# A change to a kernel

A Trainium2 kernel in raw Bass. Each change is traced through the code before it is run; then its result is given, and at the end why.

## The inputs

From the reference program:

~~~python
D_MODEL = 1024
BATCH = 1
SEQ = 512
DEPTH = 2
HEAD_DIM = 64
GROUP_HEADS = 4
GROUP_WIDTH = GROUP_HEADS * HEAD_DIM
N_GROUPS = 4
MIX_WIDTH = N_GROUPS * GROUP_WIDTH
BLOCK = 128
NEG_INF = -1e30
FOX_H = GROUP_HEADS
FOX_BIAS_INIT = 3.0
MLA_H = GROUP_HEADS
MLA_Q_RANK = D_MODEL // 4
MLA_KV_RANK = D_MODEL // 8
MLA_NOPE = HEAD_DIM
MLA_ROPE = HEAD_DIM // 2
MLA_V = HEAD_DIM
ROPE_THETA = 10000.0
SB_H = GROUP_HEADS
SWA_H = GROUP_HEADS
SWA_KV_H = 2
WINDOW = 128
D_FF = ((8 * D_MODEL + 767) // 768) * 256
ALPHA = (2.0 * DEPTH) ** 0.25
BETA = (8.0 * DEPTH) ** -0.25
SPLIT_SIZES = (
    FOX_H * HEAD_DIM, FOX_H * HEAD_DIM, FOX_H * HEAD_DIM, FOX_H,
    MLA_Q_RANK, MLA_KV_RANK, MLA_ROPE,
    SB_H * HEAD_DIM, SB_H * HEAD_DIM, SB_H * HEAD_DIM,
    SWA_H * HEAD_DIM, SWA_KV_H * HEAD_DIM, SWA_KV_H * HEAD_DIM,
)
IN_WIDTH = sum(SPLIT_SIZES)
MIX_WIDTH_2 = D_MODEL
DA_WIDTH = MIX_WIDTH_2 // 2
SC_WIDTH = MIX_WIDTH_2 // 4
DA_HEAD_DIM = 64
Q_BLOCK = 128
def setup_inputs(seed=0):
    out = dict(first_inputs(seed))
    for name, value in second_inputs(seed + 1).items():
        if name != "x":
            out[name + "_2"] = value
    return out
def setup_inputs(seed=0):
    import zlib
    import numpy as np
    out = dict(_drawn_inputs(seed))
    spreads = {}
    factors = {'fox_b_f': 26.392,
     'mla_g_q': 8.0,
     'mla_g_kv': 4.183,
     'swa_sinks': 3.68,
     'mix_g': 2.832,
     'ffn1_norm_2': 4.28,
     'lam_k1_2': 5.857,
     'lam_k2_2': 8.0,
     'subln_gain_2': 20.45,
     'lru_conv_b_2': 13.626,
     'lru_ba_2': 170.939,
     'lru_bx_2': 64.0,
     'ffn2_norm_2': 6.345,
     'final_norm_2': 21.102,
     'mix_norm_2': 3.077,
     'lru_wa_2': 3.109}
    for name, (base, spread) in spreads.items():
        noise = np.random.default_rng([zlib.crc32(name.encode()), seed]).standard_normal(out[name].shape)
        drawn = base * np.exp(spread * noise) if base else spread * noise
        out[name] = __import__('jax').numpy.asarray(drawn.astype(out[name].dtype))
    for name, factor in factors.items():
        out[name] = (out[name] * factor).astype(out[name].dtype)
    return out
~~~

## The kernel

This version passes the check below. Parts that the changes do not touch are left out, as marked.

~~~python
from contextlib import ExitStack, contextmanager
import math
import numpy as np
import concourse.bass as bass
from concourse import mybir
F32 = mybir.dt.float32
F32R = mybir.dt.float32r
ALU = mybir.AluOpType
ACT = mybir.ActivationFunctionType
AX = mybir.AxisListType
P = 128
D = 1024
S = 512
DEPTH = 2
HD = 64
DC = D // P
# ... lines 17 to 20 left out
ALPHA = (2.0 * DEPTH) ** 0.25
ROPE = 32
BUCKETS = 32
SLOTS = 4
# ... lines 25 to 30 left out
UNITS = DEPTH * (B1_UNITS + B2_UNITS)
# ... lines 32 to 37 left out
LAYERS = ("layer1", "layer2")
# ... lines 39 to 52 left out
    first = LN_HALVED[tag]
    return [(c, None) for c in range(first)] + [(c, s) for s in range(2) for c in range(first, DC)]
def ln_key(tag, c, s, *name):
    return (*(name or LN_SOURCE[tag]), c) + (() if c < LN_HALVED[tag] else (s,))
def ln_cut(s):
# ... lines 58 to 65 stand in the diff
FILLERS = ((("sq", 0), 0, 3), (("sk", 0), 3, 6), (("sq", 1), 6, 8), (("sk", 1), 8, 10), (("sv", 0), 10, 12),
           (("sv", 1), 12, 14), (("sv", 2), 14, 16), (("sv", 3), 16, 18), ("wk", 18, 20), (("wq", 0), 20, 22),
           (("wq", 1), 22, 25))
BEFORE_SINKS = {(tag, h, i) for n, (tag, p, i) in enumerate(STREAM[:-2]) if STREAM[n + 2][0] == "swa" for h in PAIRS[tag][p]}
LAST_STICK = 3 * GROUP_ITEMS - 1
# ... lines 71 to 84 left out
    for key, begin, end in DIFF_FILLERS:
# ... lines 86 to 90 left out
    return next((key for key, _, end in DIFF_FILLERS if end == n), None)
def head_ending_at(n):
    return DIFF_ITEMS[n][0] if 0 <= n < len(DIFF_ITEMS) and DIFF_ITEMS[n][1] == TT - 1 else None
def item_at(n):
    return STREAM[n] if 0 <= n < len(STREAM) else None
def pair_ending_at(n):
    item = item_at(n)
# ... lines 98 to 103 left out
    for key, begin, end in FILLERS:
# ... lines 105 to 109 left out
    return next((key for key, _, end in FILLERS if end == n), None)
# ... lines 111 to 113 left out
def t5_parts(bank):
    out = []
    for m in range(8):
        lo, hi = max(m * T5W, bank * S), min((m + 1) * T5W, (bank + 1) * S)
        if lo < hi:
            out.append((m, lo - bank * S, slice(lo - m * T5W, hi - m * T5W)))
    return out
class Counts:
# ... lines 122 to 126 left out
    def laps(self, layer):
        for l in range(DEPTH):
# ... lines 129 to 132 left out
    def within(self, layer, l):
        kept, self.lap = self.lap, (layer, l)
        yield
        self.lap = kept
# ... lines 137 to 146 left out
class Signal:
    def __init__(self, counts, sem, name, credit=0):
        self.counts, self.sem, self.name, self.credit = counts, sem, name, credit
# ... lines 150 to 153 left out
    def leave(self, name, rounds):
# ... lines 155 to 157 left out
        for key in mine:
# ... lines 159 to 161 left out
        self.counts.found[self.name] = self.events
    def here(self, key):
        return (*self.counts.lap, key) if self.counts.lap else key
    def find(self, key):
        known = self.counts.known[self.name]
        if self.here(key) in known:
            return self.here(key)
        return key if key in known else next(k for k in ((layer, DEPTH - 1, key) for layer in LAYERS) if k in known)
    def done(self, key, n=1):
        key = self.here(key)
        assert key not in self.events, (self.name, key)
        self.total += n
        self.events[key] = [self.total, {}]
        self.open[-1].append(key)
        self.counts.found[self.name] = self.events
        return self.sem, n
    def number(self, key, rounds=None):
        known = self.counts.known
        return self.count(self.find(key), rounds) if known else 1
    def count(self, found, rounds=None):
        value, loops = self.counts.known[self.name][found]
        here = {name: i for name, _, i in self.counts.loops}
# ... lines 184 to 186 left out
    def after(self, key, rounds=None):
        return self.sem, self.number(key, rounds)
    def before(self, key):
        return self.sem, self.number(key) - self.credit
    def carried(self, first, again):
        if not self.counts.known:
            return self.sem, 1
        layer, l = self.counts.lap
        return self.sem, self.count((layer, l - 1, again)) if l else self.number(first)
    def slot(self, key, depth):
        if not self.counts.known:
            return 0
        value, loops = self.counts.known[self.name][self.find(key)]
        assert all(each % depth == 0 for each, _ in loops.values()), (self.name, key, loops)
        return (value - self.credit - 1) % depth
def build(nc, t, known):
    counts = Counts(known)
    loop = counts.loop
    with ExitStack() as ctx:
# ... lines 206 to 210 left out
        counts.signals = []
        def signal(name, credit=0):
            s = Signal(counts, ctx.enter_context(nc.semaphore(name)), name, credit)
            counts.signals.append(s)
# ... lines 215 to 240 left out
        xn_hi, xn_lo = overlay(("xn_hi", [P, DC, S], F32R), ("xn_lo", [P, DC, S], F32R))
# ... lines 242 to 296 left out
        x_in = [signal(f"x_in{c}") for c in range(DC)]
# ... lines 298 to 304 left out
        w_split = signal("w_split", SLOTS)
        w_used = signal("w_used", SLOTS)
        half_used = signal("half_used", SLOTS)
# ... lines 308 to 321 left out
        x_lo = signal("x_lo")
# ... lines 323 to 338 left out
            return (end_read if c < 2 else v_read).after(("wout", c))
        block = ctx.enter_context(nc.Block())
        @block.sync
        def _(sp):
            for kind, n in HEAD:
# ... lines 344 to 349 stand in the diff
                sp.dma_start(dest, t[name]).then_inc(*rel_in.done(name, 16))
            for name, dest in (("ident", ident[:, :]), ("mask", work[:, 0, 0:P]), ("strict", work[:, 0, P:2 * P])):
                sp.dma_start(dest, t[name]).then_inc(*const_in.done(name, 16))
            with loop(sp, "stream", UNITS // SLOTS - 1) as i:
                for u in range(SLOTS):
                    sp.wait_ge(*w_split.before(("unit", u)))
                    sp.dma_start(raw[:, u, :], t["w_stream"][i + 1, u]
                                 ).then_inc(*raw_in[u].done("unit", 16))
            for s, cut in enumerate(HALVES):
                for c in range(0, DC, 2):
                    sp.wait_ge(*scaled.after(("final", c + 1, s)))
                    sp.dma_start(t["out"][:, c:c + 2, cut], resid[:, c:c + 2, cut]).then_inc(*out_done.done(("out", c, s), 16))
            sp.wait_ge(*out_done.after(("out", DC - 2, 1)))
        @block.gpsimd
        def _(pool):
# ... lines 365 to 370 left out
            with loop(pool, "stream", UNITS // SLOTS - 1):
                for u in range(SLOTS):
                    pool.wait_ge(*raw_in[u].after("unit"))
                    for n, (left, cut) in enumerate(((half_used, slice(0, UNIT // 2)), (w_used, slice(UNIT // 2, UNIT)))):
                        pool.wait_ge(left.sem, w_split.before(("unit", u))[1])
                        pool.tensor_tensor(zero[:, 1:2], zero[:, 0:1], zero[:, 0:1], ALU.add)
                        pool.tensor_copy(w_hi[:, u, cut], raw[:, u, cut]).then_inc(*hi_split.done(("unit", u, n)))
                        pool.wait_ge(*hi_split.after(("unit", u, n)))
                        ins = pool.tensor_tensor(w_lo[:, u, cut], raw[:, u, cut], w_hi[:, u, cut].bitcast(F32), ALU.subtract)
                    ins.then_inc(*w_split.done(("unit", u)))
        @block.tensor
        def _(pe):
            def a_bank(key):
# ... lines 384 to 388 left out
            def s_banks(keys):
                pe.wait_ge(*s_read.before(keys[-1]))
                return [bank_s[s_read.slot(key, 4)] for key in keys]
            def unit(key):
                pe.wait_ge(w_split.sem, w_used.number(key))
                return w_used.slot(key, SLOTS)
            def mm3(out, lhs_hi, lhs_lo, rhs_hi, rhs_lo, first, last):
                pe.matmul(out, lhs_hi, rhs_hi, start=first, stop=False)
                pe.matmul(out, lhs_hi, rhs_lo, start=False, stop=False)
                return pe.matmul(out, lhs_lo, rhs_hi, start=False, stop=last)
            def w_tile(u, k, n=P):
                return w_hi[:, u, k * n:(k + 1) * n], w_lo[:, u, k * n:(k + 1) * n]
            def project(key, bank, wait=None, hi=xn_hi, lo=xn_lo, inside={}):
                u = unit(key)
                b = bank(key)
                for c in range(DC):
                    if wait:
                        pe.wait_ge(*wait(c))
                    if c in inside:
                        inside[c]()
                    mm = mm3(b[:, :], *w_tile(u, c), hi[:, c, :], lo[:, c, :], c == 0, c == DC - 1)
                    if c == DC // 2 - 1:
                        mm.then_inc(*half_used.done(key))
                mm.then_inc(*w_used.done(key))
            def is_split(tag):
                return lambda c: x_lo.after((tag, c))
            def project_rows(tag, n_units, cols):
                per = DC // n_units
                banks = []
                for n in range(n_units):
                    u = unit((tag, "unit", n))
                    for tile in range(TT):
                        if n == 0:
                            banks.append((v_bank if tile % 2 else a_bank)((tag, tile)))
                        cut = slice(tile * P, (tile + 1) * P)
                        for k in range(per):
                            c = n * per + k
                            mm = mm3(banks[tile][:, 0:cols], xn_hi[:, c, cut], xn_lo[:, c, cut],
                                     *w_tile(u, k, cols), c == 0, c == DC - 1)
                            if tile == TT - 1 and k == per // 2 - 1:
                                mm.then_inc(*half_used.done((tag, "unit", n)))
                        if n == n_units - 1 and tile < TT - 1:
                            mm.then_inc(*sums.done((tag, tile)))
                    mm.then_inc(*w_used.done((tag, "unit", n)))
            def token_sums(key, source, n=0, bank=stat_bank):
                for tile in range(TT):
                    mm = pe.matmul(bank[:, n + tile:n + tile + 1], source[:, tile * P:(tile + 1) * P],
# ... lines 436 to 442 left out
            def spread(tag, groups=1):
                pe.wait_ge(*factor_ready.after(tag))
                for g in range(groups):
                    to_rows(bank_s[g], g * TT).then_inc(*sums.done((tag, "spread", g)))
# ... lines 447 to 449 left out
            def early_sums(tag, ready, source):
                pe.wait_ge(*ready)
                token_sums((tag, "sum"), source, 0, a_bank(tag))
# ... lines 453 to 456 left out
            def ln_stats(tag, s):
# ... lines 458 to 464 left out
                for n, sources in enumerate((of_sums, of_squares)):
                    for _, ready in sources:
                        pe.wait_ge(*ready)
                    for t in range(2):
                        column = bank_s[0][:, 4 * s + 2 * n + t:4 * s + 2 * n + t + 1]
                        tile = slice((2 * s + t) * P, (2 * s + t + 1) * P)
                        for k, (source, _) in enumerate(sources):
# ... lines 472 to 474 left out
            def ln_spread(tag, s):
                for n, name in enumerate(("rstd", "offset")):
                    pe.wait_ge(*factor_ready.after((tag, name, s)))
                    to_rows(factor_banks(s)[n][:, HALVES[1]], 16 * s + 10 + 2 * n, 2).then_inc(*sums.done((tag, name, s)))
            def out_chunks(bank, c, ks):
                u = w_used.slot(("wo", c), SLOTS)
                for k in ks:
                    if c == 0 or k < OUTS_IN_STREAM:
                        pe.wait_ge(*x_lo.after(("mixnorm", k)))
                    mm = mm3(bank[:, :], *w_tile(u, k), xn_hi[:, k, :], xn_lo[:, k, :], k == 0, k == DC - 1)
                    if k == DC // 2 - 1:
                        mm.then_inc(*half_used.done(("wo", c)))
                return mm
            def project_out(tag):
                banks = [v_bank(("wo", 0)), None, out_in_scores]
                def chunks(c, ks):
                    return out_chunks(banks[c], c, ks)
                unit(("wo", 0))
                chunks(0, range(0, 4))
                early_sums("swa", added.after(("swa", "squares")), group_squares[:, 0, :])
                unit(("wo", 1))
                banks[1] = v_bank(("wo", 1))
# ... lines 497 to 503 left out
                for c in range(OPEN_OUTS, DC - 2):
                    u = unit(("wo", c))
                    b = v_bank(("wo", c))
                    for k in range(DC):
                        if c == OPEN_OUTS and k == 4:
                            ln_shift_sum(tag)
                        mm = mm3(b[:, :], *w_tile(u, k), xn_hi[:, k, :], xn_lo[:, k, :], k == 0, k == DC - 1)
                        if k == DC // 2 - 1:
                            mm.then_inc(*half_used.done(("wo", c)))
                    mm.then_inc(*w_used.done(("wo", c)))
                used = [unit(("wo", c)) for c in (DC - 2, DC - 1)]
                for s, cut in enumerate(HALVES):
                    for c, u in zip((DC - 2, DC - 1), used):
                        b = v_bank(("wo", c, s))
                        for k in range(DC):
# ... lines 519 to 522 left out
                            mm = mm3(b[:, cut], *w_tile(u, k), xn_hi[:, k, cut], xn_lo[:, k, cut], k == 0, k == DC - 1)
                            if s == 1 and k == DC // 2 - 1:
                                mm.then_inc(*half_used.done(("wo", c)))
                        mm.then_inc(*(w_used.done(("wo", c)) if s else sums.done(("wo", c, s))))
            FIRST_HIDDEN = ((("gate0", 0), a_bank), (("up0", 0), v_bank), (("gate0", 1), a_bank), (("up0", 1), v_bank))
            def project_halves(tag, keys, wait, stats, spread_factors):
                units, banks = {}, {}
                def chunk(n, c, s):
                    key, bank = keys[n]
                    if n == 0:
                        pe.wait_ge(*wait(c, s))
                    if key not in units:
                        units[key], banks[key] = unit(key), bank(key)
                    cut = HALVES[s]
                    mm = mm3(banks[key][:, cut], *w_tile(units[key], c), xn_hi[:, c, cut], xn_lo[:, c, cut], c == 0, c == DC - 1)
                    if s == 1 and c == DC // 2 - 1:
                        mm.then_inc(*half_used.done(key))
# ... lines 540 to 547 left out
                        chunk(*piece, 0)
                for at in range(DC + LN_LAG):
                    for first, c in ((0, at), (2, at - LN_LAG)):
                        if 0 <= c < DC:
                            chunk(first, c, 1)
# ... lines 553 to 572 stand in the diff
                    if tile // 2 in opened:
                        pe.matmul(column, work[:, 2, rows], ones[:, 0:1], start=True, stop=False, skip_group_check=True)
                    if tile // 2 in closed:
                        mm = pe.matmul(column, work[:, (DC - 1) % 2, rows], ones[:, 0:1], start=False, stop=True,
                                       skip_group_check=True)
                mm.then_inc(*sums.done(("final", "sum", s)))
            def final_spread(s):
                pe.wait_ge(*factor_ready.after(("final", s)))
                to_rows(final_factor(s), 32 + 2 * s, 2).then_inc(*sums.done(("final", "spread", s)))
            def down(tag, norm=None, done=1):
                for c in range(DC):
                    halves = HALVES if norm and c == DC - 1 else (slice(0, S),)
                    for s, cut in enumerate(halves):
                        key = (tag, "down", c, s) if len(halves) > 1 else (tag, "down", c)
                        b = v_bank(key)
                        for f in range(FC):
                            i = c * FC + f
                            if i % 8 == 0 and s == 0:
                                unit((tag, "wd", i // 8))
                            u = w_used.slot((tag, "wd", i // 8), SLOTS)
                            if c == 0 and f < 2 * done:
                                pe.wait_ge(*x_lo.after((tag, f"h{f // 2}", f % 2)))
                            elif c == 0:
                                pe.wait_ge(*x_lo.after((tag, "h", f % 2), f // 2 - done))
                            mm = mm3(b[:, cut], *w_tile(u, i % 8), h_hi[:, f, cut], h_lo[:, f, cut], f == 0, f == FC - 1)
                            if s == len(halves) - 1 and (i % 8 == 3 and f < FC - 1 or i % 8 == 4 and f == 0):
                                mm.then_inc(*half_used.done((tag, "wd", i // 8)))
# ... lines 600 to 615 left out
            def ffn_rest(tag, done=1):
                with loop(pe, tag, FC // 2 - done):
                    for k in range(2):
                        project((tag, "gate", k), a_bank)
                        project((tag, "up", k), v_bank)
            def ffn(tag, split, stats, norm=None):
                project((tag, "gate0", 0), a_bank, split)
                project((tag, "up0", 0), v_bank, inside={3: lambda: square_sums(*stats)})
                project((tag, "gate0", 1), a_bank, inside={2: lambda: spread(stats[0])})
                project((tag, "up0", 1), v_bank)
                ffn_rest(tag)
                down(tag, norm)
            def ffn_halves(tag):
                def first_sums():
                    with counts.within("layer1", DEPTH - 1):
                        ready = added.after(("first", DC - 1, 1))
# ... lines 632 to 640 stand in the diff
            def bias_table():
                pe.wait_ge(*rel_in.after("bucket_of"))
                pe.wait_ge(*dve_step.after("rel_lo"))
                rows = slice(0, BUCKETS + 1)
                for n in range(6):
                    b = bank_s[n] if n < 4 else a_bank(("t5", n))
# ... lines 647 to 651 left out
            def late_half(tag, layer, l):
                def stats():
                    with counts.within(layer, l):
                        ln_stats(tag, 1)
                def spread_factors():
                    with counts.within(layer, l):
                        ln_spread(tag, 1)
                return stats, spread_factors
            def turn(key, source, n):
                pe.wait_ge(*probs_ready.after(key))
                b = a_bank(key)
# ... lines 663 to 668 left out
            def pair_values(tag, p):
# ... lines 670 to 677 left out
                for i in range(TT):
                    for j in range(first_block(tag, i), i + 1):
                        for k, h in enumerate(PAIRS[tag][p]):
# ... lines 681 to 715 left out
            def sv_chunks(tile, chunks):
                first = w_used.slot(("sv", "unit", 0), SLOTS)
# ... lines 718 to 720 left out
                for c in chunks:
                    if tile == 0 and c in (0, 2, 5):
                        unit(("sv", "unit", (0, 2, 5).index(c)))
                    cols = slice(c * 384, (c + 1) * 384)
                    mm = mm3(filler_bank[("sv", tile)][:, 0:384], xn_hi[:, c, cut], xn_lo[:, c, cut],
                             rows_hi[:, cols], rows_lo[:, cols], c == 0, c == DC - 1)
                    if tile == TT - 1 and c in (1, 3, 6):
                        mm.then_inc(*half_used.done(("sv", "unit", (1, 3, 6).index(c))))
                    if tile == TT - 1 and c in (2, 5, 7):
                        mm.then_inc(*w_used.done(("sv", "unit", (2, 5, 7).index(c))))
                    elif c == DC - 1:
                        mm.then_inc(*sums.done(("sv", tile)))
            def filler(n):
# ... lines 734 to 741 left out
                u = unit(key) if 0 in chunks else w_used.slot(key, SLOTS)
                for c in chunks:
                    mm = mm3(filler_bank[key][:, :], *w_tile(u, c), xn_hi[:, c, :], xn_lo[:, c, :], c == 0, c == DC - 1)
                    if c == DC // 2 - 1:
                        mm.then_inc(*half_used.done(key))
# ... lines 747 to 768 left out
            def attention():
                scores = dict(fox=fox_scores, mla=mla_scores, stick=stick_scores, swa=swa_scores)
                for n in range(len(STREAM) + TURN_LAG + 1):
                    if item_at(n):
                        tag, p, i = item_at(n)
# ... lines 774 to 780 left out
                    if n == len(STREAM):
                        unit(("wo", 2))
# ... lines 783 to 785 left out
                    if pair_ending_at(n - TURN_LAG - 1):
                        pair_values(*pair_ending_at(n - TURN_LAG - 1))
                    filler(n)
                    m = n - TURN_LAG
                    if item_at(m):
                        tag, p, i = item_at(m)
                        for k, h in enumerate(PAIRS[tag][p]):
# ... lines 793 to 796 left out
            def diff():
                def scores(item):
# ... lines 799 to 801 left out
                    banks = s_banks([("diff", h, i, m) for m in range(2)])
# ... lines 803 to 819 left out
                def filler(n):
# ... lines 821 to 826 left out
                    for c in chunks:
                        mm = mm3(filler_bank[key][:, :], *w_tile(u, c), xn_hi[:, c, :], xn_lo[:, c, :], c == 0, c == DC - 1)
                        if c == DC // 2 - 1:
                            mm.then_inc(*half_used.done(key))
                    if DC - 1 in chunks:
                        mm.then_inc(*w_used.done(key))
                banks = {}
                def end_chunks(c, ks):
                    u = w_used.slot(("wout", c), SLOTS)
                    for k in ks:
                        if c == 0:
                            pe.wait_ge(*x_lo.after(("subln", k)))
                        mm = mm3(banks[c][:, :], *w_tile(u, END_ORDER.index(k)), mix_hi[:, k, :], mix_lo_of(k),
                                 k == END_ORDER[0], k == END_ORDER[-1])
                        if k == END_ORDER[DC // 2 - 1]:
                            mm.then_inc(*half_used.done(("wout", c)))
# ... lines 843 to 895 left out
                for c in range(OPEN_ENDS, DC):
                    u = unit(("wout", c))
                    b = v_bank(("wout", c))
                    for k in range(DC):
                        mm = mm3(b[:, :], *w_tile(u, k), mix_hi[:, k, :], mix_lo_of(k), k == 0, k == DC - 1)
                        if k == DC // 2 - 1:
                            mm.then_inc(*half_used.done(("wout", c)))
                    mm.then_inc(*w_used.done(("wout", c)))
            pe.sem_inc(w_used.sem, SLOTS)
            pe.sem_inc(half_used.sem, SLOTS)
            pe.wait_ge(*fills.after("ones"))
            for l in counts.laps("layer1"):
# ... lines 908 to 925 left out
                for c in range(2):
                    pe.wait_ge(*x_lo.after(("lat", c)))
                for n in range(4):
                    b = v_bank(("uq", n))
                    for c in range(2):
                        mm = mm3(b[:, :], *w_tile(u, c * TT + n), lat_hi[:, c, :], lat_lo[:, c, :], c == 0, c == 1)
                        if n == 3 and c == 0:
                            mm.then_inc(*half_used.done("uq"))
                    mm.then_inc(*(sums.done(("uq", n)) if n < 3 else w_used.done("uq")))
                u = unit("ukv")
                pe.wait_ge(*x_lo.after(("lat", 2)))
                for p in range(2):
                    b = a_bank(("uk", p))
                    mm3(b[:, :], *w_tile(u, p), lat_hi[:, 2, :], lat_lo[:, 2, :], True, True).then_inc(*sums.done(("uk", p)))
                if l == 0:
                    pe.wait_ge(*dve_step.after(("t5", 3)))
                for n, tiles in enumerate(UV_TILES):
                    b = latent_rows_bank(n)
                    for k, tile in enumerate(tiles):
# ... lines 945 to 947 left out
                        if n == 0 and k == 0:
                            mm.then_inc(*half_used.done("ukv"))
# ... lines 950 to 996 left out
        def _(act):
            def a_bank(key):
# ... lines 999 to 1007 left out
            def copy_bank(key, ready, out, rows=slice(0, P), n=S, func=ACT.Copy, **kw):
                act.wait_ge(*ready.after(key))
                act.activation(out, a_bank(key)[rows, 0:n], func, **kw).then_inc(*a_read.done(key))
# ... lines 1011 to 1019 left out
            def keep_sums(key, g):
                act.wait_ge(*sums.after((key, "sum")))
                act.activation(small[:, g * TT:(g + 1) * TT], a_bank(key)[:, 0:TT], ACT.Copy).then_inc(*a_read.done(key))
            def gained(tag, column, ready):
                for c in range(DC):
                    ready(c)
                    act.activation(xn_hi[:, c, :], resid[:, c, :], ACT.Copy, scale=par2[:, column + c:column + c + 1]
# ... lines 1027 to 1030 left out
            def final_norm():
# ... lines 1032 to 1038 left out
                for s, cut in enumerate(HALVES):
# ... lines 1040 to 1044 left out
            def first_square(c, s):
                act.wait_ge(*affine.after(("ln2", c, s)))
                if s == 0 and c >= 2:
                    act.wait_ge(*added.after(("first", max(c - 2, 1), 0)))
                if s == 1 and c >= 4:
                    act.wait_ge(*added.after(("first", max(c - 4, 1), 1)))
                square(("first", c, s), resid[:, c, HALVES[s]], first_place(c, s))
            def norm_ln(tag, columns, last=False):
# ... lines 1053 to 1064 left out
                def apply(s, at):
                    cut = HALVES[s]
                    for c in range(DC):
# ... lines 1068 to 1070 left out
                        act.activation(xn_hi[:, c, cut], resid[:, c, cut], ACT.Identity, scale=hi_gain, bias=hi_bias
# ... lines 1072 to 1086 left out
                if last:
                    for c in range(FIRST_EARLY):
                        first_square(c, 0)
                apply(1, {})
                if last:
                    for c in range(FIRST_EARLY, DC):
                        first_square(c, 0)
                act.wait_ge(*affine.after((tag, DC - 1, 1)))
            def ffn(tag):
                def hidden(k, at, gate, up, h):
                    act.wait_ge(*w_used.after((tag, gate, k)))
                    act.activation(work[:, k, :], a_bank((tag, gate, k))[:, :], ACT.Silu
# ... lines 1099 to 1107 left out
            def ffn_scaled(tag, stats, done=1):
                def leave_bank(key):
                    act.wait_ge(*w_used.after(key))
                    act.activation(work[:, key[2], :], a_bank(key)[:, :], ACT.Copy).then_inc(*a_read.done(key))
# ... lines 1112 to 1126 left out
            def write_sink(key, n, k):
                _, p, i = item_at(n)
# ... lines 1129 to 1138 left out
            def keep_turned(n):
# ... lines 1140 to 1144 left out
                act.activation(probs2_t[:, h % 2, turned_at(i):turned_at(i) + i + 1, :],
                               a_bank(key)[:, 0:(i + 1) * P].rearrange("p (j q) -> p j q", q=P), ACT.Copy
                               ).then_inc(*a_read.done(key))
            heads = [(h, i) for h in range(4) for i in range(TT)]
            def keep_pair(m):
                tag, p, i = item_at(m)
# ... lines 1151 to 1153 left out
                for k, h in enumerate(PAIRS[tag][p]):
                    act.wait_ge(*turned.after((tag, h, i)))
                    act.activation(probs_t[:, k, turned_at(i) + lo:turned_at(i) + i + 1, :],
                                   a_bank((tag, h, i))[:, 0:n * P].rearrange("p (j q) -> p j q", q=P), ACT.Copy
                                   ).then_inc(*a_read.done((tag, h, i)))
            def stick_item(n):
                tag, p, i = item_at(n)
                w = (i + 1) * P
                for k, h in enumerate(PAIRS["stick"][p]):
# ... lines 1163 to 1167 left out
                    if item_at(n - 2)[0] == "stick":
                        _, q, j = item_at(n - 2)
# ... lines 1170 to 1174 left out
            def softmax_item(n):
                tag, p, i = item_at(n)
                width = min(i + 1, 2) * P + 1 if tag == "swa" else (i + 1) * P
                for k, h in enumerate(PAIRS[tag][p]):
                    exp_item((tag, h, i), probs[:, (2 * n + k) % 8, :], width, 2 * (n % GROUP_ITEMS) + k)
                    if (tag, h, i) in BEFORE_SINKS:
                        write_sink((tag, h, i), n + 2, k)
            def attention():
                act.wait_ge(*w_used.after("ukv"))
                act.wait_ge(*x_lo.after(("lat", 2)))
                act.wait_ge(*v_read.after(("uq", 3)))
# ... lines 1186 to 1196 stand in the diff
                    if group_at(n, 4) == "stick":
                        group_square("stick", range(1, 2))
                    if group_at(n, 5):
                        keep_sums(group_at(n, 5), GROUPS.index(group_at(n, 5)))
                    if n == APPLY_STEP + 1:
# ... lines 1202 to 1222 left out
            for n in range(2):
                act.dma_start(resid[:, n, :], t["x"][n]).then_inc(*x_in[n].done("x", 16))
            act.wait_ge(*fills.after("eps"))
            act.activation(small[:, 31:32], zero[:, 0:1], ACT.Copy).then_inc(*act_step.done("copy_table"))
            for n in range(2, X_ON_ACT):
                act.dma_start(resid[:, n, :], t["x"][n]).then_inc(*x_in[n].done("x", 16))
            for kind, n in HEAD:
                if kind == "x":
                    act.wait_ge(*x_in[n].after("x"))
# ... lines 1232 to 1240 left out
            for l in counts.laps("layer1"):
# ... lines 1242 to 1285 left out
                for p in range(2):
                    act.wait_ge(*sums.after(("uk", p)))
                    act.activation(mla_k[0:HD, 2 * p, :], a_bank(("uk", p))[0:HD, :], ACT.Copy)
                    copy_bank(("uk", p), sums, mla_k[0:HD, 2 * p + 1, :], rows=slice(HD, P))
                for n, tiles in enumerate(UV_TILES):
# ... lines 1291 to 1298 left out
                keep_sums("swa", 3)
                mix_root(3, 1)
                mix_hi_of(3)
                norm_ln("ln1", ("ln1_g", "ln1_b"))
                ffn("ffn")
                norm_ln("ln2", ("ln2_g", "ln2_b"), l == DEPTH - 1)
# ... lines 1305 to 1315 stand in the diff
                root("rms2", 1)
                act.dma_start(lru_w[:, :, :], t["lru_w"][l]).then_inc(*lru_in.done("lru_w", 16))
                t5 = da_v[:, :, :].rearrange("p t c -> p (t c)").rearrange("p (m k) -> p m k", k=256)
                act.dma_start(t5, t["t5_skewed"]).then_inc(*par_in.done("tables2", 16))
                for n in range(2):
# ... lines 1321 to 1391 left out
                act.wait_ge(*x_lo.after(("rms3", DC - 1)))
# ... lines 1393 to 1395 left out
                if l < DEPTH - 1:
# ... lines 1397 to 1400 left out
        def _(dve):
# ... lines 1402 to 1406 left out
            def split_lo(tag, c, source, hi=xn_hi, lo=xn_lo):
                dve.wait_ge(*x_hi.after((tag, c)))
                dve.tensor_tensor(lo[:, c, :], source, hi[:, c, :].bitcast(F32), ALU.subtract
                                  ).then_inc(*x_lo.done((tag, c)))
            def split_lo_half(tag, c, s):
                dve.wait_ge(*x_hi.after((tag, c, s)))
                dve.tensor_tensor(xn_lo[:, c, HALVES[s]], resid[:, c, HALVES[s]], xn_hi[:, c, HALVES[s]].bitcast(F32),
                                  ALU.subtract).then_inc(*x_lo.done((tag, c, s)))
# ... lines 1415 to 1423 left out
            def apply_norm(tag, groups, per, source, par, hi, lo):
                total = groups * per
                for c in range(total + 1):
                    if c < total:
                        g, last = c // per, c % per == per - 1
                        if c % per == 0:
                            dve.wait_ge(*sums.after((tag, "spread", g)))
                        if c >= 4:
                            dve.wait_ge(*x_lo.after((tag, c - 4)))
# ... lines 1433 to 1446 left out
            def factor(tag):
                dve.wait_ge(*sums.after((tag, "sum")))
                inverse_root(tag, 1, D, 1e-6)
                dve.wait_ge(*sums.after((tag, "spread", 0)))
                step(dve.tensor_copy(scale_by[:, :], bank_s[0][:, :]), (tag, "factor"))
            def gained_lo(tag, column, c):
                dve.wait_ge(*x_hi.after((tag, c)))
                dve.scalar_tensor_tensor(out=xn_lo[:, c, :], in0=resid[:, c, :], scalar=par2[:, column + c:column + c + 1],
                                         in1=xn_hi[:, c, :].bitcast(F32), op0=ALU.mult, op1=ALU.subtract
                                         ).then_inc(*x_lo.done((tag, c)))
# ... lines 1457 to 1462 left out
            def first_add(c, s):
                dve.wait_ge(*squared.after(("first", c, s)))
                if c > 1:
                    dve.wait_ge(*added.after(("first", c - 1, s)))
                dve.tensor_tensor(ln_sum[:, HALVES[s]], first_place(0, s) if c == 1 else ln_sum[:, HALVES[s]],
                                  first_place(c, s), ALU.add).then_inc(*added.done(("first", c, s)))
            def norm_ln(tag, ready, last=False):
# ... lines 1470 to 1515 left out
                def split_lo_gained(c, s):
                    dve.wait_ge(*x_hi.after((tag, c, s)))
                    dve.scalar_tensor_tensor(out=xn_lo[:, c, HALVES[s]], in0=resid[:, c, HALVES[s]],
                                             scalar=col(par2, C2, "ffn1", c), in1=xn_hi[:, c, HALVES[s]].bitcast(F32),
                                             op0=ALU.mult, op1=ALU.subtract).then_inc(*x_lo.done((tag, c, s)))
# ... lines 1521 to 1593 left out
            def hidden_lo(tag, k, at, h):
                dve.wait_ge(*x_hi.after((tag, h, k)))
                dve.tensor_tensor(h_lo[:, at, :], work[:, 2 + k:3 + k, :], h_hi[:, at, :].bitcast(F32),
                                  ALU.subtract).then_inc(*x_lo.done((tag, h, k)))
# ... lines 1598 to 1628 left out
            def final_norm():
# ... lines 1630 to 1636 left out
                for s, cut in enumerate(HALVES):
# ... lines 1638 to 1646 left out
                    dve.wait_ge(*sums.after(("final", "spread", s)))
# ... lines 1648 to 1689 left out
            def keep_filler(key):
                if key[0] == "sv":
                    tile = key[1]
                    dve.wait_ge(*(sums.after(key) if tile < TT - 1 else w_used.after(("sv", "unit", 2))))
# ... lines 1694 to 1702 left out
            def attention():
                for n in range(len(STREAM) + TURN_LAG + 2):
# ... lines 1705 to 1708 left out
                    if item_at(n - 1):
                        (break_stick if item_at(n - 1)[0] == "stick" else normalize)(n - 1)
# ... lines 1711 to 1730 left out
                    late = 3 if pair_ending_at(n - TURN_LAG - 3) == ("swa", 0) else 2
                    ended = pair_ending_at(n - TURN_LAG - late)
# ... lines 1733 to 1745 left out
            def mix_apply_chunk(c):
# ... lines 1747 to 1750 left out
                if c >= 4:
                    dve.wait_ge(*x_lo.after(("mixnorm", c - 4)))
# ... lines 1753 to 1768 left out
            for kind, n in HEAD:
# ... lines 1770 to 1790 left out
            for l in counts.laps("layer1"):
# ... lines 1792 to 1831 left out
                for n, column in enumerate((C1["g_q"], C1["g_q"] + 1, C1["g_kv"])):
                    dve.wait_ge(*sums.after(("lat", "spread", n // 2)))
# ... lines 1834 to 1842 left out
                for tile in (1, 3):
                    dve.wait_ge(*(sums.after(("fv", 1)) if tile == 1 else w_used.after(("fv", "unit", 1))))
# ... lines 1845 to 1863 left out
                mix_lo_group(3)
                norm_ln("ln1", lambda c, s: sums.after(("wo", c, s)) if s == 0 else w_used.after(("wo", c)))
                ffn("ffn")
                if l == DEPTH - 1:
                    dve.wait_ge(*par2_in.after("first"))
# ... lines 1869 to 1879 stand in the diff
                for m, (q, k) in enumerate((("lq1", "lk1"), ("lq2", "lk2"))):
                    ins = dve.tensor_tensor(small[0:HD, 64 + m:65 + m], par2[0:HD, C2[q]:C2[q] + 1],
                                            par2[0:HD, C2[k]:C2[k] + 1], ALU.mult)
                ins.then_inc(*dve_step.done("lam_products"))
                factor("rms2")
# ... lines 1885 to 1914 left out
                for k in (11, 9, 7, 5, 3):
                    step(dve.scalar_tensor_tensor(out=p, in0=p, scalar=1.0 / k, in1=s2, op0=ALU.add, op1=ALU.mult), ("sp", k))
# ... lines 1917 to 1973 left out
                def late_lo(c):
                    dve.wait_ge(*x_hi.after(("subln", c)))
                    dve.tensor_tensor(mix_lo_of(c), mix2[:, c, :], mix_hi[:, c, :].bitcast(F32), ALU.subtract
                                      ).then_inc(*x_lo.done(("subln", c)))
# ... lines 1978 to 1991 left out
                def head_lo(h):
                    dve.wait_ge(*x_hi.after(("subln", h)))
                    dve.tensor_tensor(mix_lo_of(h), work[:, h, :], mix_hi[:, h, :].bitcast(F32), ALU.subtract
                                      ).then_inc(*x_lo.done(("subln", h)))
# ... lines 1996 to 1998 left out
                def keep_value_rows(tile):
                    dve.wait_ge(*(sums.after(("v2", 1)) if tile == 1 else w_used.after(("v2", "unit", 3))))
# ... lines 2001 to 2211 left out
~~~

## The check

Each version is built for the chip and then run in the instruction-level simulator with its race detector on. The run must end, and the outputs must be finite and agree with the reference within bounds. A version can fail by a data race, a semaphore race, a deadlock, NaN or inf, wrong values, a read of memory that it has not written, or a refusal by the build. The simulator fills memory that was never written with NaN and refuses most reads of bytes that still belong to an earlier tile.

## Change 1, to the kernel above

~~~diff
--- before.py
+++ after.py
@@ -58,8 +58,9 @@
     return slice(0, S) if s is None else HALVES[s]
 PAIRS = dict(fox=((0, 1), (2, 3)), mla=((0, 1), (2, 3)), stick=((0, 1), (2, 3)), swa=((0, 2), (1, 3)))
 TURN_LAG = 2
-HEAD = (("w", 0), ("x", 0), ("x", 1), ("w", 1), ("x", 2), ("x", 3), ("w", 2), ("x", 4), ("x", 5), ("w", 3), ("x", 6), ("x", 7))
-HEAD_LAG = 2
+HEAD = (("w", 0), ("x", 0), ("x", 1), ("x", 2), ("x", 3), ("x", 4), ("w", 1), ("x", 5), ("w", 2), ("x", 6), ("x", 7), ("w", 3))
+HEAD_ORDER = (*((0, c) for c in range(5)), *((1, c) for c in range(5)), (0, 5), (1, 5), *((2, c) for c in range(6)),
+              (0, 6), (1, 6), (2, 6), (0, 7), (1, 7), (2, 7), *((3, c) for c in range(DC)))
 X_ON_ACT = 5
 STREAM = [(tag, p, i) for tag in GROUPS for p in range(2) for i in range(TT)]
 GROUP_ITEMS = 2 * TT
@@ -344,6 +345,8 @@
                 if kind == "x" and n >= X_ON_ACT:
                     sp.dma_start(resid[:, n, :], t["x"][n]).then_inc(*x_in[n].done("x", 16))
                 elif kind == "w":
+                    if n == 1:
+                        sp.wait_ge(*x_in[1].after("x"))
                     sp.dma_start(raw[:, n, :], t["w_stream"][0, n]).then_inc(*raw_in[n].done("head", 16))
             for name, dest in (("rel", rel[0:BUCKETS, :]), ("rel_far", rel_far[0:BUCKETS, :]),
                                ("bucket_of", bucket_of[0:BUCKETS + 1, :])):
@@ -553,20 +556,17 @@
                             chunk(first + 1, c, 1)
             def project_first(keys):
                 units, banks = {}, {}
-                for n in range(DC + (len(keys) - 1) * HEAD_LAG):
-                    for p, (key, bank) in enumerate(keys):
-                        c = n - p * HEAD_LAG
-                        if not 0 <= c < DC:
-                            continue
-                        if p == 0:
-                            pe.wait_ge(*x_lo.after(("in1", c)))
-                        if c == 0:
-                            units[key], banks[key] = unit(key), bank(key)
-                        mm = mm3(banks[key][:, :], *w_tile(units[key], c), xn_hi[:, c, :], xn_lo[:, c, :], c == 0, c == DC - 1)
-                        if c == DC // 2 - 1:
-                            mm.then_inc(*half_used.done(key))
-                        if c == DC - 1:
-                            mm.then_inc(*w_used.done(key))
+                for n, c in HEAD_ORDER:
+                    key, bank = keys[n]
+                    if n == 0:
+                        pe.wait_ge(*x_lo.after(("in1", c)))
+                    if c == 0:
+                        units[key], banks[key] = unit(key), bank(key)
+                    mm = mm3(banks[key][:, :], *w_tile(units[key], c), xn_hi[:, c, :], xn_lo[:, c, :], c == 0, c == DC - 1)
+                    if c == DC // 2 - 1:
+                        mm.then_inc(*half_used.done(key))
+                    if c == DC - 1:
+                        mm.then_inc(*w_used.done(key))
             def final_sums(s, opened, closed):
                 for tile in (2, 3, 0, 1):
                     column, rows = final_column(tile), slice(tile * P, (tile + 1) * P)
@@ -632,9 +632,9 @@
                     square_sums("rms1", ready, ln_sum[:, :])
                 project_halves("ln2", [((tag, *part), bank) for part, bank in FIRST_HIDDEN],
                                lambda c, s: x_lo.after(("ln2", c, s)), *late_half("ln2", "layer1", DEPTH - 1))
-                project((tag, "gate1", 0), a_bank, inside={3: first_sums})
-                project((tag, "up1", 0), v_bank, inside={4: lambda: spread("rms1")})
-                project((tag, "gate1", 1), a_bank)
+                project((tag, "gate1", 0), a_bank)
+                project((tag, "up1", 0), v_bank, inside={2: first_sums})
+                project((tag, "gate1", 1), a_bank, inside={2: lambda: spread("rms1")})
                 project((tag, "up1", 1), v_bank)
                 ffn_rest(tag, 2)
                 down(tag, None, 2)
@@ -1186,11 +1186,11 @@
                 for n in range(len(STREAM) + TURN_LAG):
                     if n == 3 * GROUP_ITEMS:
                         mix_root(0, EARLY_ROWS)
-                    if n > LAST_STICK:
+                    if n >= LAST_STICK + TURN_LAG:
                         keep_pair(n - TURN_LAG)
                     if item_at(n):
                         (stick_item if item_at(n)[0] == "stick" else softmax_item)(n)
-                    if item_at(n - TURN_LAG) and n <= LAST_STICK:
+                    if item_at(n - TURN_LAG) and n < LAST_STICK + TURN_LAG:
                         keep_pair(n - TURN_LAG)
                     if group_at(n, 3):
                         group_square(group_at(n, 3), range(1) if group_at(n, 3) == "stick" else range(2))
@@ -1305,11 +1305,14 @@
             with counts.within("layer1", DEPTH - 1):
                 act.wait_ge(*sums.after(("ln2", "stats", 1)))
                 act.wait_ge(*added.after(("first", DC - 1, 0)))
-                for c in range(DC):
+                for c in range(4):
                     first_square(c, 1)
             with counts.within("layer2", 0):
                 for k in range(2):
                     copy_bank(("ffn1", "gate0", k), w_used, work[:, k, :])
+            with counts.within("layer1", DEPTH - 1):
+                for c in range(4, DC):
+                    first_square(c, 1)
             for l in counts.laps("layer2"):
                 ffn_scaled("ffn1", "rms1", 1 if l else 2)
                 gained("rms2", C2["mix"], lambda c: act.wait_ge(*v_read.after(("ffn1", "down", c))))
@@ -1869,11 +1872,14 @@
                 norm_ln("ln2", lambda c, s: sums.after(("ffn", "down", c, s)) if s == 0 else down_ready("ffn", c),
                         l == DEPTH - 1)
             with counts.within("layer1", DEPTH - 1):
-                for c in range(1, DC):
+                for c in range(1, 4):
                     first_add(c, 1)
             with counts.within("layer2", 0):
                 for k in range(2):
                     keep(("ffn1", "up0", k), w_used, work[:, 2 + k, :])
+            with counts.within("layer1", DEPTH - 1):
+                for c in range(4, DC):
+                    first_add(c, 1)
             for l in counts.laps("layer2"):
                 ffn_scaled("ffn1", "rms1", 1 if l else 2)
                 down("ffn1", lambda c: gained_lo("rms2", C2["mix"], c))
~~~

### Trace

1. The hunks, in order.
 - `HEAD` is reordered and `HEAD_ORDER` replaces `HEAD_LAG`. This touches the x and weight load order, `x_in`, `raw_in`, `w_split`.
 - The sync queue gains `sp.wait_ge(*x_in[1].after("x"))` before the load of weight unit 1.
 - `project_first` follows `HEAD_ORDER`. It touches four projection banks, `w_used`, `half_used`.
 - `ffn_halves` moves `first_sums` into `up1 0` at c = 2 and `spread("rms1")` into `gate1 1` at c = 2.
 - The scalar `attention` moves the before/after switch of `keep_pair` from n = 24 to n = 25.
 - The scalar layer boundary does squares 0..3, copies `gate0` to `work[:, 0:2]`, then does squares 4..7.
 - The vector layer boundary does adds 1..3, keeps `up0` in `work[:, 2:4]`, then does adds 4..7.

2. Does the new sync wait close a cycle? The sync queue walks w0, then skips x0..x4 because `n >= X_ON_ACT` is false, then waits on x_in[1], then issues w1, x5, w2, x6, x7, w3. x1 is issued by the scalar queue in `for n in range(2): act.dma_start(...)`, at the head of the printed scalar program and before any wait there. That load needs nothing from w1, so the wait ends. The semaphore belongs to chunk 1 alone and `done("x", 16)` gives the full 16, which the Trainium skill says is the only value meaning that all data landed. No mixing of two loads on it.

3. Does every x and w still occur once? `HEAD` holds w0..w3 and x0..x7, each once, with w in ascending order and x in ascending order. The vector and scalar loops over `HEAD` therefore finish `x_lo ("in1", c)` in the order 0..7. The w splits keep order 0..3, so `unit` still maps count 1..4 to units 0..3. The loop bodies are partly left out, so any staging tied to the old alternation cannot be read.

4. `HEAD_ORDER` by hand: (0,0)..(0,4); (1,0)..(1,4); (0,5),(1,5); (2,0)..(2,5); (0,6),(1,6),(2,6); (0,7),(1,7),(2,7); (3,0)..(3,7). That is 8 chunks for each of four keys, 32 in all.
 - Only n = 0 waits on `x_lo`. (1,5) follows (0,5); (2,5) follows (0,5); (2,6) follows (0,6); (2,7) follows (0,7); key 3 follows all. The tensor queue executes its waits in order, so every read of `xn_lo` is covered.
 - Chunks of each key ascend, so `start=True` comes at c = 0 and `stop` at c = 7. Up to three keys hold open groups at once. `first_mm` clears a bank's bits, so two keys in one bank would be harmful, but the old lag-2 schedule had all four groups open (at old n = 6, chunks 6, 4, 2, 0), each accumulating over the full bank, so the four banks must be distinct. Calls of `bank(key)` still run 0, 1, 2, 3.

5. Counts: `half_used` fires at (0,3), (1,3), (2,3), (3,3); `w_used` at (0,7), (1,7), (2,7), (3,7). Both orders are 0, 1, 2, 3, so GpSimd's refill threshold for unit u still names the right key. Does a refill start early? `w_hi[:, 0, 0:UNIT//2]` is refilled after (0,3), when chunks 0..3 are consumed; the rest after (0,7). Closed by the per-half waits.

6. Deadlock in the head: (1,0) waits on w1, whose load waits only on x1. (0,5) now stands behind key 1, but x5 and w1 both come from loads that wait on nothing in the tensor queue. Closed.

7. `first_sums` waits on `added ("first", 7, 1)`. Producers: scalar squares 4..7 follow the `gate0` copies; vector adds 4..7 follow the `up0` keeps. Both need `w_used` of `gate0` and `up0`, whose last increments occur in `project_halves`, ahead of `first_sums` on the tensor queue. Square 4 waits on add max(0,1) = 1, square 5 on add 1, square 6 on add 2, square 7 on add 3. All lie in the vector's first batch, before its keeps. No cycle.

8. `spread("rms1")` now waits inside `gate1 1`. Between old and new places the tensor queue must open the `gate1 1` bank and read its unit. The `gate0` banks have been released by `copy_bank` before `ffn_scaled`. `sums` still sees "sum" before "spread", with no other `sums` event printed between them. The factor steps of `ffn_scaled` are left out, but a later spread cannot be required sooner than the old one by `gate1 1`'s bank, since the release needed is that of `gate0`.

9. Can `copy_bank` overwrite `work[:, 0:2]` too early? The scalar queue has already waited for `sums ("ln2", "stats", 1)` and `added ("first", 7, 0)`, so the tensor readers of the second normalisation and the vector adds of half 0 are behind it. What was lost is the wait on adds up to 3 of half 1. Does a half-1 place lie in `work[:, 0:2]`? In the passing code the copies followed square 7 without any wait on adds 4..7, so places there would already race with those adds. That rules slots 0 and 1 out.

10. Does a half-1 place lie in `work[:, 2:4]`? Formerly the keeps followed all adds on the vector queue. Now squares 4..7 on the scalar queue would overwrite the kept `up0`. Waits show a ring of four for s = 1 (`max(c - 4, 1)`). `first_place` is in lines left out, so this cannot be closed or confirmed. The split at exactly 4 matches the ring depth but settles nothing about the address. This is the largest open item.

11. Does `ln_sum` survive the pause? Add 4 waits on `added` of add 3, and the printed keeps write only `work[:, 2:4]`. Order of `squared` and `added` stays 0..7, so their counts do not change meaning. `counts.within("layer1", DEPTH - 1)` sets the lap, so the keys match those that `first_sums` looks up.

12. Attention: `LAST_STICK` = 3·8 − 1 = 23. n = 23 keeps 21 afterwards in both versions; n = 24 keeps 22 before item 24 in the old, after it in the new; n = 25 keeps 23 first in both. Does item 24 need keep 22? The tensor queue puts scores(24) ahead of turn(22), and probs slots for 24 are (48+k)%8 = 0, 1 against 4, 5 for item 22, so no printed operand overlaps. turn(22) needs the vector's step on item 22, which comes at n = 23 through `n - 1`. No printed edge goes from keep 22 to item 24. The sinks written for stick items, and lines inside `keep_pair`, are left out, so an edge through them cannot be excluded.

13. Weighing: the head, counts and deadlock checks close on printed lines. The riskiest new access is square 4..7 after `work[:, 2:4]` has been filled, for which the place address is unseen. The printed waits protect the ring itself: square c waits on add c − 4. No printed line shows a fault, so the forecast is a pass with a race at the layer boundary as the main alternative.

Verdict before the run: it passes the check (chance of passing: 64 in 100).

### Result

The version failed with a semaphore race.

~~~text
SemaphoreRace: Pool (I-162) increments semaphore 121:w_split from 8 to 9 and is not ordered after SP (I-17195)'s wait for it >= 8, which can be met by DVE (I-13807) (incremented it to 8) and also by this update: on hardware the wait may pass after either.
~~~

## Trying a fix

The message sets Pool's increment of `w_split` from 8 to 9, the first streamed split, against SP's wait for 8; DVE's eighth count is head unit 3. With a credit of 4, head splits count 5 to 8. Formerly (3,0) preceded (0,7), so PE passed `unit` for 8 before releasing slot 0. `HEAD_ORDER` puts (3,0) after (0,7). Pool's gates, `half_used` and `w_used` at 5, therefore open without unit 3 being split. Its increment could then stand in for DVE's, for SP and also for PE's own wait for 8. A repair can order Pool's first increment after the head's eighth count. A wait ahead of Pool's stream loop supplies that and keeps the new PE order. The head's key is not printed, so 2 * SLOTS gives the number.

~~~diff
--- before.py
+++ after.py
@@ -372,4 +372,5 @@
             pool.memset(ones[:, :], 1.0).then_inc(*fills.done("ones"))
             pool.wait_ge(*fills.after("ones"))
+            pool.wait_ge(w_split.sem, 2 * SLOTS)
             with loop(pool, "stream", UNITS // SLOTS - 1):
                 for u in range(SLOTS):
~~~

Pool cannot make count 9 before it has seen 8, so every streamed increment follows all increments counted by the waits of SP and PE for 5 to 8. The head needs no streamed unit to reach 8, so the wait should end, and it adds no count. The main risk is a fault the early stop hid: squares 4 to 7 may overlap `work[:, 2:4]` after the vector keeps, since `first_place` is not printed. Chance of passing: 77 in 100.

The patched version passed the check.

The run confirms that a wait for 8 ahead of Pool's stream loop is enough; the patched version was not run on a chip. It cures the fault, but also holds back slot 0's copies, though only the first streamed increment needed the order; a wait just before that increment, or (3,0) before (0,7), would serve too. That Pool's gates "therefore open without unit 3 being split" does not follow from `HEAD_ORDER` alone: it also needs the new `HEAD`, which moved w3 behind x7. "DVE's eighth count" is the semaphore's eighth.

## Why change 1 failed

The rule: an increment that a wait did not count, but that could meet it in place of one that it counted, must be ordered after the wait or after the increments that it counted. Two chains gave that order before. On the tensor queue, key 3 was opened at old n = 6, one step before key 0's last chunk. In `HEAD`, w3 stood ahead of x6 and x7, so with DVE walking `HEAD` in order (likely, as the loop's body is left out) chunk 7 implied that w3 was split. Either chain was enough, and the change removed both.

A chip could be harmed (not run): SP would overwrite `raw[:, 3, :]` before its split, and `unit` would admit key 3 early. Pool still has a copy and a subtract to run after (0,7), which likely makes this window narrow.

The trace in hindsight. Step 5 stopped short. It rightly checked that GpSimd's "refill threshold for unit u still names the right key" and ended "Closed by the per-half waits", which guards `w_hi` against being overwritten. It never asked what else Pool's `ins.then_inc(*w_split.done(("unit", u)))` can satisfy. Step 3 had already treated the order as safe because w and x each ascend; it left open only staging tied to the old alternation, and did not ask which orderings the interleaving itself carries. Its conclusion that `unit` still maps the counts to units 0..3 was false: with the credit the head's counts are 5 to 8, and a value of 8 no longer proved that unit 3 was split. Step 4 wrote down that at old n = 6 key 3 was already at chunk 0, but used it only for the banks. Step 13's statement that the head and counts checks "close on printed lines" was therefore false, and so was its "No printed line shows a fault": the printed `HEAD_ORDER` lets Pool's gate open before key 3's wait.

The printed code let the lost order on the tensor queue be found, though DVE's splits of the head stand in left-out lines: list the producers of `w_split`, then ask for each what holds back its first increment under the new `HEAD` and `HEAD_ORDER`.

Step 10's open item about squares 4..7 and `work[:, 2:4]` was no fault that the check found: the patched version keeps that layer boundary unchanged and passed. The same holds for the attention switch in step 12.

To carry over. When a change reorders the producers of a counted semaphore that a second engine also increments, or the consumers whose progress releases that engine, check that each increment of the second engine that a wait does not count, but that could meet it in place of one that it counts, is still ordered after that wait, or after the increments that the wait counts, and not only that each kind keeps its own order.
